# A change to a kernel

A Trainium2 kernel in raw Bass. Each change is traced through the code before it is run; then its result is given, and at the end why.

## The inputs

From the reference program:

~~~python
D_MODEL = 2048
BATCH = 1
SEQ = 256
DEPTH = 1
DEC_BATCH = 8
DEC_SEQ = 1
PAST_LEN = 1024
PAGE_SIZE = 128
A_HEADS = 8
A_DH = 128
A_W = A_HEADS * A_DH
MOBA_BLOCK = 256
MOBA_TOPK = 3
MOBA_Q_CHUNK = 32
T5_BUCKETS = 32
T5_MAX_DIST = 128
R_HEADS = 4
R_DK = 256
R_DV = 256
R_KW = R_HEADS * R_DK
R_VW = R_HEADS * R_DV
RET_CHUNK = 128
RET_ROPE_BASE = 10000.0
M_HEADS = 4
M_DH = 256
M_W = M_HEADS * M_DH
N_MEM = 256
D_FF = 5632
EPS = 1e-6
NEG_INF = -1e30
IN_SECTIONS = (A_W, A_W, A_W, R_KW, R_KW, R_VW, R_VW, M_W)
SPLIT_POINTS = tuple(int(s) for s in np.cumsum(IN_SECTIONS)[:-1])
IN_COLS = int(sum(IN_SECTIONS))
kernel_name = "hybrid_moba_retention_memory_decoder_step"
_drawn_inputs = setup_inputs
def setup_inputs(seed: int = 0) -> dict:
    key = jax.random.key(seed)
    ks = iter(jax.random.split(key, 48))
    n_pages = PAST_LEN // PAGE_SIZE
    used = DEC_BATCH * n_pages
    n_pool = used + used // 4
    def nrm(shape, scale):
        return jax.random.normal(next(ks), shape, jnp.float32) * scale
    def gain(shape):
        return 1.0 + nrm(shape, 0.05)
    page_table = jax.random.permutation(next(ks), n_pool)[:used].reshape(DEC_BATCH, n_pages).astype(jnp.int32)
    return {
        "x_prompt": nrm((BATCH, SEQ, D_MODEL), 1.0),
        "x_sample": nrm((DEC_BATCH, DEC_SEQ, D_MODEL), 1.0),
        "mem_prompt": nrm((BATCH, N_MEM, D_MODEL), 1.0),
        "cache_k": nrm((DEPTH, n_pool, PAGE_SIZE, A_HEADS, A_DH), 1.0),
        "cache_v": nrm((DEPTH, n_pool, PAGE_SIZE, A_HEADS, A_DH), 1.0),
        "cache_mem_k": nrm((DEPTH, DEC_BATCH, N_MEM, M_HEADS, M_DH), 1.0),
        "cache_mem_v": nrm((DEPTH, DEC_BATCH, N_MEM, M_HEADS, M_DH), 1.0),
        "state_ret": nrm((DEPTH, DEC_BATCH, R_HEADS, R_DK, R_DV), 0.1),
        "page_table": page_table,
        "t5_table": nrm((T5_BUCKETS, A_HEADS), 0.5),
        "ffn1_norm": gain((DEPTH, D_MODEL)),
        "ffn1_w1": nrm((DEPTH, D_MODEL, D_FF), D_MODEL ** -0.5),
        "ffn1_w3": nrm((DEPTH, D_MODEL, D_FF), D_MODEL ** -0.5),
        "ffn1_w2": nrm((DEPTH, D_FF, D_MODEL), D_FF ** -0.5),
        "mix_norm": gain((DEPTH, D_MODEL)),
        "mem_norm": gain((DEPTH, D_MODEL)),
        "w_in": nrm((DEPTH, D_MODEL, IN_COLS), D_MODEL ** -0.5),
        "w_mem_kv": nrm((DEPTH, D_MODEL, 2 * M_W), D_MODEL ** -0.5),
        "w_gate": nrm((DEPTH, D_MODEL, 3 * D_MODEL), D_MODEL ** -0.5),
        "b_gate": nrm((DEPTH, 3 * D_MODEL), 0.1),
        "w_br_moba": nrm((DEPTH, A_W, D_MODEL), A_W ** -0.5),
        "w_br_ret": nrm((DEPTH, R_VW, D_MODEL), R_VW ** -0.5),
        "w_br_mem": nrm((DEPTH, M_W, D_MODEL), M_W ** -0.5),
        "w_out": nrm((DEPTH, D_MODEL, D_MODEL), D_MODEL ** -0.5),
        "ffn2_norm": gain((DEPTH, D_MODEL)),
        "ffn2_w1": nrm((DEPTH, D_MODEL, D_FF), D_MODEL ** -0.5),
        "ffn2_w3": nrm((DEPTH, D_MODEL, D_FF), D_MODEL ** -0.5),
        "ffn2_w2": nrm((DEPTH, D_FF, D_MODEL), D_FF ** -0.5),
        "final_norm": gain((D_MODEL,)),
    }
def setup_inputs(seed=0):
    import zlib
    import numpy as np
    out = dict(_drawn_inputs(seed))
    spreads = {}
    factors = {'b_gate': 4.43, 'ffn2_norm': 3.003}
    for name, (base, spread) in spreads.items():
        noise = np.random.default_rng([zlib.crc32(name.encode()), seed]).standard_normal(out[name].shape)
        drawn = base * np.exp(spread * noise) if base else spread * noise
        out[name] = jnp.asarray(drawn.astype(out[name].dtype))
    for name, factor in factors.items():
        out[name] = (out[name] * factor).astype(out[name].dtype)
    return out
~~~

## The kernel

This version passes the check below. Parts that the changes do not touch are left out, as marked.

~~~python
import numpy as np
import concourse.bass as bass
import concourse.mybir as mybir
F32 = mybir.dt.float32
F32R = mybir.dt.float32r
I32 = mybir.dt.int32
ALU = mybir.AluOpType
ACT = mybir.ActivationFunctionType
AX = mybir.AxisListType
P = 128
D_MODEL, SEQ, DEC, PAST, PAGE = 2048, 256, 8, 1024, 128
A_HEADS, A_DH, MOBA_BLOCK, MOBA_TOPK, T5_BUCKETS, T5_MAX_DIST = 8, 128, 256, 3, 32, 128
# ... lines 13 to 17 left out
KT = D_MODEL // P
BT = BR_W // P
UK, UC = 8, 256
# ... lines 21 to 46 left out
def constants():
# ... lines 48 to 59 left out
    return {
        "ident": np.eye(P, dtype=np.float32),
# ... lines 62 to 68 left out
def build(nc, d, o, sem, PS, block):
    base = -(-nc.sbuf_base // 64) * 64
    def at(name, shape, offset, dt=F32):
        return nc.alloc_sbuf_tensor_at(name, [P, *shape], dt, offset=base + offset)
    ROWT = N * 4
    T8 = BT * ROWT
    A_X = 0
    A_H = A_X + KT * ROWT
    A_HID = A_H + 2 * KT * ROWT
    A_RAW = A_HID + 2 * HID * ROWT
    A_SPLIT = A_RAW + 4 * UK * UC * 4
    A_EV = A_SPLIT + 4 * UK * UC * 4
    A_SMALL = A_EV + 8 * ROWT
    A_MID = A_SMALL + 2656
# ... lines 83 to 86 left out
    D0 = M_S + 2048
    D1 = D0 + 8192
    D2 = D1 + 8192
    M_END = D2 + 4352
    assert M_END + 256 <= nc.sbuf_usable_end - base
    xT = at("xT", [KT, N], A_X)
    hH = at("hH", [KT, N], A_H, F32R)
    hL = at("hL", [KT, N], A_H + KT * ROWT, F32R)
    hidH = at("hidH", [HID, N], A_HID, F32R)
    hidL = at("hidL", [HID, N], A_HID + HID * ROWT, F32R)
    gH = at("gH", [KT, N], A_HID, F32R)
    gL = at("gL", [KT, N], A_HID + KT * ROWT, F32R)
    hid2H = at("hid2H", [HID, N], A_H, F32R)
    hid2L = at("hid2L", [HID, N], A_H + HID * ROWT, F32R)
    raw = at("raw", [4, UK, UC], A_RAW)
    splitH = at("splitH", [2, UK, UC], A_SPLIT, F32R)
    splitL = at("splitL", [2, UK, UC], A_SPLIT + 2 * UK * UC * 4, F32R)
    EV = at("EV", [8, N], A_EV)
    off = A_SMALL
    def small(name, shape, dt=F32):
        nonlocal off
        t = at(name, shape, off, dt)
        off += -(-int(np.prod(shape)) * 4 // 32) * 32
        assert off <= A_MID
        return t
    ident = small("ident_s", [P])
    ones = small("ones", [P])
    gT = small("gT", [P])
    A_RINV = off
    rinv = small("rinv", [N])
    bias0 = small("bias0", [A_HEADS])
    MX = small("MX", [2, 2, 2])
# ... lines 119 to 125 stand in the diff
    mtok = at("mtok", [2, D_MODEL], A_MID)
    xtok = at("xtok", [2, D_MODEL], A_MID + 16384)
    stok = at("stok", [D_MODEL], A_MID + 32768)
    diag = at("diag", [3, P], A_MID + 40960)
    tsum = at("tsum", [4, 8], A_MID + 40960 + 1536)
    rmem = at("rmem", [N_MEM], D2)
    junk = at("junk", [D_MODEL], A_EV)
    memH = at("memH", [KT, N_MEM], A_HID, F32R)
    memL = at("memL", [KT, N_MEM], A_HID + KT * N_MEM * 4, F32R)
    yT = at("yT", [KT, N], A_HID)
# ... lines 136 to 142 stand in the diff
    T5 = A_MID + 32768
    t5w = at("t5w", [A_HEADS], T5)
    bkp = at("bkp", [SEQ], T5 + 64)
    bkd = at("bkd", [PAST], T5 + 1088)
    t5row = at("t5row", [2 * SEQ], T5 + 5184)
    biasD0 = at("biasD0", [NPAGES * A_HEADS], T5 + 7232)
    ring = at("ring", [RING, BR_W], M_RING)
    normX = at("normX", [KT, N], M_RING)
    qB = at("qB", [2, BR_W], M_QB)
    qM = at("qM", [BR_W], D2)
    S_A = at("S_A", [DEC, NPAGES, A_HEADS], M_S)
    S_M = at("S_M", [DEC, 2, M_HEADS], M_END)
    own = at("own", [BT, DEC], A_RINV)
    vaS = at("vaS", [BT, DEC], A_RINV + 256)
    ptab = at("ptab", [DEC * NPAGES], A_RINV + 512, I32)
    grS = at("grS", [BT, DEC], A_RINV + 768)
    qaT = at("qaT", [BT, N], D0)
    rows_qa = at("rows_qa", [BR_W], D0 + T8)
    cosT = at("cosT", [N], A_EV + 4 * ROWT)
    sinT = at("sinT", [N], A_EV + 5 * ROWT)
    kdecay = at("kdecay_s", [R_HEADS, 2], D2 + 3 * ROWT)
    krT = at("krT", [BT, N], H1)
    vrT = at("vrT", [BT, N], H2)
    qrT = at("qrT", [BT, N], H0)
    grT = at("grT", [BT, N], H3)
    krTok = at("krTok", [2, BR_W], A_X)
    vrTok = at("vrTok", [2, BR_W], A_X + 8192)
    rows_vr = at("rows_vr", [BR_W], D0)
    st = at("st", [2, 2, R_DV], D0 + 4096)
    decay = at("decay_s", [R_HEADS, SEQ + P], D1)
    sqR = at("sqR", [2, 2, SEQ], H2)
# ... lines 174 to 178 left out
    vB = at("vB", [2, BR_W], A_EV)
# ... lines 180 to 188 left out
    rowsS = at("rowsS", [BR_W], D2)
    rows_va = at("rows_va", [BR_W], D0)
    accT = at("accT", [KT, N], A_X)
# ... lines 192 to 197 left out
    orow = at("orow", [2, 2, P], A_EV + 4 * ROWT)
# ... lines 199 to 203 left out
    bias = at("bias", [2, 2, SEQ], D2)
    biasD = at("biasD", [NPAGES, A_HEADS], D2 + 4096)
    gateA = at("gateA", [KT, N], H2)
    mgH = at("mgH", [KT, N], H2, F32R)
    mgL = at("mgL", [KT, N], M_RING, F32R)
    def dec_tiles(kind, where, S, pages, heads):
        t = {"S": S, "L": at(f"{kind}_L", [DEC, pages, heads], where)}
        g = where + DEC * pages * heads * 4
        for k, n in enumerate(("mp", "mx", "se", "rd", "om", "eo", "t", "x1")):
# ... lines 213 to 224 left out
    DM = dec_tiles("M", D2, S_M, 2, M_HEADS)
    scratch = {n: nc.dram_tensor(f"scratch_{n}", list(s), F32, kind="Internal").ap() for n, s in {
        "t5": (A_HEADS, P, 2 * SEQ), "qa": (DEC, BR_W), "vr": (DEC, BR_W), "qm": (DEC, BR_W), "biasD": (P, NPAGES * A_HEADS),
        "mkT": (P, BT * N_MEM), "mv": (N_MEM, BR_W), "x": (P, KT * N), "qaT": (P, BT * N), "kaT": (P, BT * N),
# ... lines 229 to 236 left out
    gain_turned, gain_set, mem_turned, mem_hi, mem_lo = map(sem, (
        "gain_turned", "gain_set", "mem_turned", "mem_hi", "mem_lo"))
# ... lines 239 to 241 left out
    y_made, y_turned, y_out, y_r, y_scaled, y_scaled2, y_sent = map(sem, (
        "y_made", "y_turned", "y_out", "y_r", "y_scaled", "y_scaled2", "y_sent"))
    dve_link = sem("dve_link")
    warm = at("warm", [8], D2 + 3 * ROWT + 64)
    gain2_in = sem("gain2_in")
    mem_in = [sem(f"mem_in{g}") for g in range(4)]
    x_in = [sem(f"x_in{g}") for g in range(3)]
    gain_in, ident_in, rot_in, kdecay_in, decay_in, t5_in, pt_in = map(sem, (
        "gain_in", "ident_in", "rot_in", "kdecay_in", "decay_in", "t5_in", "pt_in"))
# ... lines 251 to 278 left out
    def wait_count(eng, s, n):
        if not (isinstance(n, int) and n <= 0):
            eng.wait_ge(s, n)
# ... lines 282 to 314 left out
    def sp_wide(sp, B, W, col, steps=(0, 1)):
        for c in steps:
            for u in range(4):
                sp_wide_unit(sp, B, W, col, c, u)
    def sp_ffn(sp, B0, w1, w3, w2):
        B = B0
        for t0, n in FFN_BLOCKS:
            with sp.Fori(0, n // 4) as i:
                for c in range(2):
                    for u in range(4):
                        W = w1 if u < 2 else w3
# ... lines 326 to 342 left out
    def sp_mid_unit(sp, T):
        B, c, u, nk, _ = mid(T)
        col, rows = 512 * c + UC * (u // 2), slice((u % 2) * nk * P, (u % 2 + 1) * nk * P)
        if T < T_GATE:
            col += BR_W * IN_SECTION[IN_ORDER[T // 8]]
            W = d["w_in"]
        elif in_gates(T):
            name, section, _ = BRANCHES[(T - T_GATE) // 32]
            col = UC * ((T - T_GATE) % 32 // 4)
            if u < 2:
                W = d["w_gate"]
                col += section * D_MODEL
            else:
                W = d[name]
        elif T < T_PROJ:
            W = d["w_gate"]
            col += BR_W * ((T - T_PROJ) // 8 + 2)
        elif T < T_OUT:
            W = d["w_br_moba"]
            col += BR_W * ((T - T_PROJ) // 8)
        else:
            W = d["w_out"]
# ... lines 365 to 371 left out
    def act_split(act, B, c, u, nk=UK, gate=False):
# ... lines 373 to 376 left out
        nc.scalar.activation(splitH[:, s, tiles, :], raw[:, u, 0:nk, :], ACT.Copy).then_inc(hi_ready, 1)
# ... lines 378 to 405 left out
    def pe_unit(pe, B, c, u, rhs, tiles, n, start, stop, gate=False):
# ... lines 407 to 409 left out
        for m in range(2):
            out = PS[:, 2 * (u // 2) + m, 0:n]
            for j, k in enumerate(tiles):
# ... lines 413 to 462 left out
    def pe_ffn(pe, B0, which, first, sums):
        h, hid = FFN_H[which], FFN_HID[which]
        B, steps = B0, which * FFN_UPS
        for blk, (_, n) in enumerate(FFN_BLOCKS):
# ... lines 467 to 496 left out
    def pe_sums(pe, q):
        pe.wait_ge(sq_added, 6 * q + 6)
        pe.wait_ge(sq_ready, 8 * q + 8)
        for k in range(4):
            last = nc.tensor.matmul(PS[:, 4, 0:N], ones[:, :], EV[:, 6 + k, :] if k < 2 else squares(7)[:, k - 2, :],
# ... lines 502 to 555 left out
        act_squares(act, q, p)
    def act_h_hi(act, g, p):
        hH = NORMED[g][0]
        for k in (2 * p, 2 * p + 1):
            last = nc.scalar.activation(hH[:, k, :], xT[:, k, :], ACT.Copy, scale=gT[:, g + k:g + k + 1])
        last.then_inc(h_hi, 1)
    def dve_h_lo(dve, q, g, p):
        hH, hL = NORMED[g]
        dve.wait_ge(h_hi, 8 * q + p + 1)
        for k in (2 * p, 2 * p + 1):
            last = nc.vector.scalar_tensor_tensor(hL[:, k, :], xT[:, k, :], gT[:, g + k:g + k + 1],
                                                  hH[:, k, :].bitcast(F32), ALU.mult, ALU.subtract)
        last.then_inc(h_ready, 1)
    def act_next_h(act, q, g, i):
        def evac(B, c, pr):
            act_h_pair(act, q - 1, g, 4 * i + 2 * c + pr, B, c, pr)
        return evac
    def dve_next_h(dve, q, g, i, add):
        def evac(B, c, pr):
            p = 4 * i + 2 * c + pr
            add(B, c, pr)
            if p:
                dve_h_lo(dve, q, g, p - 1)
                dve_add_squares(dve, q - 1, p - 1)
        return evac
    def act_y_pair(act, p, B, c, pr):
        act.wait_ge(pair_free[pr], 2 * B + c + 1)
        for k in (2 * p, 2 * p + 1):
            last = nc.scalar.activation(yT[:, k, :], xT[:, k, :], ACT.Copy, scale=gT[:, G_FINAL + k:G_FINAL + k + 1])
        last.then_inc(y_made, 1)
        act_squares(act, 2, p)
    def act_y_out(act, p):
# ... lines 588 to 594 stand in the diff
            dve_add_squares(dve, 2, 4 * i + 2 * c + pr - 1)
            add(B, c, pr)
        return evac
# ... lines 598 to 615 stand in the diff
        if not rest:
            pe.wait_ge(sq_added, 18)
        else:
            pe.wait_ge(sq_ready, 24)
        for k in range(2):
            sq = squares(7)[:, k, :] if rest else EV[:, 6 + k, :]
            for tt, (c0, n) in enumerate(((0, P), (P, P), (SEQ, DEC))):
                last = nc.tensor.matmul(PS[0:n, 4, tt:tt + 1], sq[:, c0:c0 + n], ones[:, 0:1],
                                        start=not rest and k == 0 and tt == 0, stop=rest and k == 1,
                                        skip_group_check=True)
        if rest:
# ... lines 627 to 634 stand in the diff
        B, ups, downs = B0, which * FFN_UPS, which * 8 * len(FFN_BLOCKS)
        on_act = split is act_split
        up = ffn_evac_act if on_act else lambda eng, up0, i: ffn_evac_dve(eng, up0, i, FFN_HID[which])
        for blk, (_, n) in enumerate(FFN_BLOCKS):
            if blk == 0:
                split_body(split, eng, B, up(eng, ups, 0), between=first)
            with eng.Fori(1 if blk == 0 else 0, n // 4) as i:
                split_body(split, eng, i + B, up(eng, ups, i))
            B += n // 4
            ups += n // 2
            for i in range(2):
                if blk < 2:
                    evac = nothing if on_act else down_evac_dve(eng, downs, i)
                else:
                    evac = last_evac(i, downs)
                split_body(split, eng, B + i, evac, last=which == 1 and blk == 2 and i == 1,
                           between=last_between(i) if blk == 2 and i == 1 else nothing)
            downs += 8
            B += 2
    def refine(link, y, m, t):
        link(nc.vector.tensor_tensor(t, y, y, ALU.mult))
        link(nc.vector.scalar_tensor_tensor(t, t, -0.5, m, ALU.mult, ALU.mult))
        link(nc.vector.scalar_tensor_tensor(y, t, 1.5, y, ALU.add, ALU.mult))
    def dve_mean(dve, q):
        dve.wait_ge(sq_used, q + 1)
        nc.vector.tensor_scalar(rs[:, :], PS[:, 4, 0:N], 1.0 / D_MODEL, EPS, ALU.mult, ALU.add).then_inc(ms_ready, 1)
    def act_root(act, q):
        act.wait_ge(ms_ready, q + 1)
        nc.scalar.activation(rt[:, :], rs[:, :], ACT.Sqrt).then_inc(sqrt_ready, 1)
    def dve_rinv(dve, link, q):
        dve.wait_ge(sqrt_ready, q + 1)
        link(nc.vector.reciprocal(rinv[:, :], rt[:, :]))
# ... lines 667 to 677 stand in the diff
                pe.wait_ge(gain_set, 1)
            for k in range(2):
                for tt in range(2):
                    last = nc.tensor.transpose(PS[:, j, k * N_MEM + tt * P:k * N_MEM + (tt + 1) * P],
                                               mtok[:, tt, (2 * j + k) * P:(2 * j + k + 1) * P], ident[:, :])
            last.then_inc(mem_turned, 1)
    def act_mem_hi(act, j):
        act.wait_ge(mem_turned, j + 1)
        for k in range(2):
            g = G_MEM + 2 * j + k
            last = nc.scalar.activation(memH[:, 2 * j + k, :], PS[:, j, k * N_MEM:(k + 1) * N_MEM], ACT.Copy,
                                        scale=gT[:, g:g + 1])
        last.then_inc(mem_hi, 1)
    def dve_mem_lo(dve, j):
        dve.wait_ge(mem_hi, j + 1)
        for k in range(2):
            g = G_MEM + 2 * j + k
            last = nc.vector.scalar_tensor_tensor(memL[:, 2 * j + k, :], PS[:, j, k * N_MEM:(k + 1) * N_MEM],
                                                  gT[:, g:g + 1], memH[:, 2 * j + k, :].bitcast(F32),
                                                  ALU.mult, ALU.subtract)
        last.then_inc(mem_lo, 1)
    def pe_mem_needed(pe, slot):
        if slot < 2:
            pe.wait_ge(mem_lo, 4 * (slot + 1))
    def pe_x_samples(pe):
        pe.wait_ge(x_in[2], 16)
        pe.wait_ge(mem_lo, 8)
        for k in range(KT):
            last = nc.tensor.transpose(PS[:, 4, k * DEC:(k + 1) * DEC], stok[0:DEC, k * P:(k + 1) * P],
                                       ident[0:DEC, 0:DEC])
        last.then_inc(x_turned, 1)
    def x_bank(j):
# ... lines 710 to 715 stand in the diff
            for tt in range(2):
                last = nc.tensor.transpose(PS[:, x_bank(j), k * SEQ + tt * P:k * SEQ + (tt + 1) * P],
                                           xtok[:, tt, (2 * j + k) * P:(2 * j + k + 1) * P], ident[:, :])
        last.then_inc(x_turned, 1)
    def act_x_samples(act):
        act.wait_ge(x_turned, 1)
        nc.scalar.activation(xT[:, :, SEQ:N], PS[:, 4, 0:KT * DEC].rearrange("p (a c) -> p a c", a=KT),
                             ACT.Copy).then_inc(x_copied, 1)
    def act_x_pair(act, j):
        act.wait_ge(x_turned, 2 + j)
        nc.scalar.activation(xT[:, 2 * j:2 * j + 2, 0:SEQ], PS[:, x_bank(j), :].rearrange("p (a c) -> p a c", a=2),
                             ACT.Copy).then_inc(x_copied, 1)
    def act_tok_squares(act, tok, rows, col, after):
        act.wait_ge(*after)
        nc.scalar.activation(junk[0:rows, :], tok, ACT.Square, accum_out=tsum[0:rows, 0, col:col + 1]).then_inc(tok_sq, 1)
        act.wait_ge(tok_sq, col + 1)
    def dve_tok_mean(dve, n, c0, c1):
        dve.wait_ge(tok_sq, c1)
        nc.vector.tensor_scalar(tsum[:, 1, c0:c1], tsum[:, 0, c0:c1], 1.0 / D_MODEL, EPS, ALU.mult,
                                ALU.add).then_inc(tok_ms, 1)
    def act_tok_root(act, n, c0, c1):
        act.wait_ge(tok_ms, n + 1)
        nc.scalar.activation(tsum[:, 2, c0:c1], tsum[:, 1, c0:c1], ACT.Sqrt).then_inc(tok_sqrt, 1)
    def dve_tok_diag(dve, link, n, c0, c1):
        dve.wait_ge(tok_sqrt, n + 1)
        if n:
            dve.wait_ge(tok_ps, n)
        link(nc.vector.reciprocal(tsum[:, 3, c0:c1], tsum[:, 2, c0:c1]))
        refine(link, tsum[:, 3, c0:c1], tsum[:, 1, c0:c1], tsum[:, 2, c0:c1])
        for col in range(c0, c1):
            last = nc.vector.tensor_scalar(diag[:, col - c0, :], ident[:, :], tsum[:, 3, col:col + 1], None, ALU.mult)
        last.then_inc(tok_diag, 1)
    def pe_tok_rows(pe, n, bank, widths):
        pe.wait_ge(tok_diag, n + 1)
        for a, width in enumerate(widths):
            last = nc.tensor.matmul(PS[:, bank, a * P:a * P + width], ones[0:width, :], diag[0:width, a, 0:width],
                                    start=a == 0, stop=True, skip_group_check=True)
        last.then_inc(tok_ps, 1)
    def dve_tok_rows(dve, n, bank, out, width):
        dve.wait_ge(tok_ps, n + 1)
        nc.vector.tensor_copy(out, PS[:, bank, 0:width]).then_inc(tok_r, 1)
        dve.wait_ge(tok_r, n + 1)
    def kv_group(q):
        return mkT0, mkTok, q % 2, q // 2
    def pe_kv_turn(pe, q):
        src, _, tt, g = kv_group(q)
        pe.wait_ge(pair_free[1], g + 1)
        pe.wait_ge(x_copied, 9)
        pe.wait_ge(tok_r, 2)
        for k in range(4):
            last = nc.tensor.transpose(PS[:, 4 + q % 4, k * P:(k + 1) * P], src[:, 4 * g + k, tt * P:(tt + 1) * P],
                                       ident[:, :])
        last.then_inc(kv_turned, 1)
    def act_kv_turn(act, q):
        _, dest, tt, g = kv_group(q)
        act.wait_ge(kv_turned, q + 1)
        nc.scalar.activation(dest[:, tt, g * 512:(g + 1) * 512], PS[:, 4 + q % 4, :], ACT.Copy).then_inc(kv_out, 1)
    def pe_start_between(pe):
        def between(slot):
# ... lines 775 to 780 stand in the diff
                for j in range(3):
                    pe_x_pair(pe, j)
            if slot == 4:
                for j in range(3, 6):
                    pe_x_pair(pe, j)
            if slot == 6:
                pe_x_pair(pe, 6)
                pe_x_pair(pe, 7)
            if slot == 7:
                pe.wait_ge(x_copied, 7)
                pe_tok_rows(pe, 1, 7, (P, P, DEC))
        return between
    def pe_t5(pe):
        pe.wait_ge(t5_in, 48)
        pe.wait_ge(kv_out, 4)
        nc.tensor.matmul(PS[0:A_HEADS, 5, 0:SEQ], t5w[0:T5_BUCKETS, :], bkp[0:T5_BUCKETS, :], start=True, stop=True)
        for g in range(NPAGES):
            nc.tensor.matmul(PS[:, 4, A_HEADS * g:A_HEADS * (g + 1)], bkd[0:T5_BUCKETS, g * P:(g + 1) * P],
                             t5w[0:T5_BUCKETS, :], start=True, stop=True)
        nc.tensor.matmul(PS[:, 4, 64:64 + A_HEADS], ones[0:1, :], t5w[0:1, :],
                         start=True, stop=True).then_inc(t5_ps, 1)
    def dve_t5(dve):
        dve.wait_ge(t5_ps, 1)
        nc.vector.memset(t5row[0:A_HEADS, SEQ:2 * SEQ], NEG_INF)
        nc.vector.tensor_copy(biasD0[:, :], PS[:, 4, 0:64])
        nc.vector.tensor_copy(bias0[:, :], PS[:, 4, 64:64 + A_HEADS])
        nc.vector.tensor_copy(t5row[0:A_HEADS, 0:SEQ], PS[0:A_HEADS, 5, 0:SEQ]).then_inc(t5_ready, 1)
    def pe_first_between(pe):
        def between(slot):
            if slot == 7:
                pe_t5(pe)
        return between
    def dve_first_between(dve):
        def between(slot):
            if slot == 7:
                dve_t5(dve)
        return between
# ... lines 818 to 823 stand in the diff
            if slot == 3:
                act.wait_ge(x_in[0], 16)
                act_tok_squares(act, xtok[:, 0, :], P, 2, (x_in[1], 16))
                act_tok_squares(act, xtok[:, 1, :], P, 3, (x_in[1], 16))
                act_tok_squares(act, stok[0:DEC, :], DEC, 4, (x_in[2], 16))
            if slot == 4:
                for j in range(3, 6):
                    act_x_pair(act, j)
                act_tok_root(act, 1, 2, 5)
            if slot == 5:
                act.wait_ge(x_copied, 4)
                for p in range(3):
                    act_h_hi(act, G_FFN1, p)
            if slot == 6:
                act_x_pair(act, 6)
                act_x_pair(act, 7)
                act.wait_ge(x_copied, 9)
                for p in range(3, 8):
                    act_h_hi(act, G_FFN1, p)
        return between
    def dve_start_between(dve, link):
        def between(slot):
            if slot == 0:
                dve_tok_rows(dve, 0, 4, rmem[:, :], N_MEM)
            if slot == 4:
                dve_tok_mean(dve, 1, 2, 5)
            if slot == 5:
                dve_tok_diag(dve, link, 1, 2, 5)
                for p in range(3):
                    dve_h_lo(dve, 0, G_FFN1, p)
            if slot == 6:
                for p in range(3, 8):
                    dve_h_lo(dve, 0, G_FFN1, p)
# ... lines 857 to 887 left out
    def act_norm_hi(act, g):
        act.wait_ge(norm_x, g + 1)
        nc.scalar.activation(gH[:, 4 * g:4 * g + 4, :], normX[:, 4 * g:4 * g + 4, :], ACT.Copy).then_inc(norm_hi, 1)
    def dve_norm_x(dve, g):
        for k in range(4 * g, 4 * g + 4):
            last = nc.vector.scalar_tensor_tensor(normX[:, k, :], xT[:, k, :], gT[:, G_MIX + k:G_MIX + k + 1],
# ... lines 894 to 911 left out
    def pe_turn(pe, name):
# ... lines 913 to 921 left out
        for k in range(4):
            if len(name) == 3:
                last = nc.tensor.transpose(PS[0:DEC, 6 + q % 2, k * P:(k + 1) * P], src[:, 4 * g + k, SEQ:N], ident[:, :])
            else:
                tt = int(name[2])
                last = nc.tensor.transpose(PS[:, 6 + q % 2, k * P:(k + 1) * P],
                                           src[:, 4 * g + k, tt * P:(tt + 1) * P], ident[:, :])
        last.then_inc(turned, 1)
    def act_turn(act, name):
        q, g = TURNS.index(name), int(name[-1])
        act.wait_ge(turned, q + 1)
        if len(name) == 3:
            nc.scalar.activation(TURN_ROW[name[:2]][0:DEC, g * 512:(g + 1) * 512], PS[0:DEC, 6 + q % 2, :],
                                 ACT.Copy).then_inc(turn_out, 1)
            return
        tt = int(name[2])
        if name[:2] == "kr":
            for h in (2 * g, 2 * g + 1):
                last = nc.scalar.activation(krTok[:, tt, h * R_DK:(h + 1) * R_DK],
                                            PS[:, 6 + q % 2, (h % 2) * R_DK:(h % 2 + 1) * R_DK], ACT.Copy,
                                            scale=kdecay[:, h, tt:tt + 1])
        else:
            last = nc.scalar.activation(TURN_TOK[name[:2]][:, tt, g * 512:(g + 1) * 512], PS[:, 6 + q % 2, :], ACT.Copy)
# ... lines 945 to 977 left out
    def copy_evac(act, T):
# ... lines 979 to 991 left out
        nc.scalar.activation(dst[:, 4 * c + 2 * pr:4 * c + 2 * pr + 2, :], pair(pr),
                             ACT.Silu if name == "gr" else ACT.Copy).then_inc(pair_free[pr], 1)
# ... lines 994 to 1027 left out
    def ret_squares(pe, h):
        pe.wait_ge(o_sq, h + 1)
        pe.wait_ge(s_out, h + 1)
        for et in range(2):
            last = nc.tensor.matmul(PS[:, 7, 0:SEQ], ones[:, :], sqR[:, h % 2, et, :], start=et == 0, stop=et == 1)
# ... lines 1033 to 1035 left out
    def act_ret_squares(act, h):
# ... lines 1037 to 1043 left out
        nc.scalar.activation(st[:, h % 2, :, :], two(PS[:, 7, :]), ACT.Copy).then_inc(s_out, 1)
    def act_ret_root(act, h):
        act.wait_ge(r_var, h + 1)
        wait_count(act, r_scaled, h - 1)
        nc.scalar.activation(rt[:, 0:SEQ], rs[:, 0:SEQ], ACT.Sqrt).then_inc(r_sqrt, 1)
    def act_ret_hi(act, h):
        act.wait_ge(r_scaled, h + 1)
        nc.scalar.activation(orH[:, 2 * h:2 * h + 2, 0:SEQ], retT[:, 2 * h:2 * h + 2, 0:SEQ], ACT.Copy).then_inc(r_hi, 1)
# ... lines 1052 to 1098 left out
    def act_chunk(act, i):
        k = i % CHUNKS
        act.wait_ge(s_in[k], 16 * (i // CHUNKS + 1))
        for h in range(R_HEADS):
            last = nc.scalar.activation(chunk[k][:, h, :], chunk[k][:, h, :], ACT.Copy, scale=GAMMA[h])
# ... lines 1104 to 1140 left out
    def act_row_copy(act, n):
# ... lines 1142 to 1146 left out
        nc.scalar.activation(row_tile(n)[:, n % 2, :, :], two(PS[:, 4, 0:2 * P]), ACT.Copy).then_inc(row_sb, 1)
    def pe_row_turn(pe, n):
# ... lines 1149 to 1152 left out
        for et in range(2):
            last = nc.tensor.transpose(PS[:, turn_bank(n), et * P:(et + 1) * P], row_tile(n)[:, n % 2, et, :], ident[:, :])
# ... lines 1155 to 1172 left out
    def pe_samp(pe):
        pe.wait_ge(o_sq, R_HEADS + 1)
        for et in range(2):
            last = nc.tensor.matmul(PS[:, 5, 0:R_HEADS * DEC], ones[:, :], orS2[:, et:BT:2, :], start=et == 0, stop=et == 1)
# ... lines 1177 to 1180 left out
    def act_samp_root(act):
        act.wait_ge(r_var, R_HEADS + 1)
        nc.scalar.activation(RT_, RV, ACT.Sqrt).then_inc(r_sqrt, 1)
# ... lines 1184 to 1209 left out
    def uses():
# ... lines 1211 to 1216 left out
        for b, T in enumerate(MEM_AT):
# ... lines 1218 to 1226 left out
    PAGE_NO = {page: n for n, page in enumerate(PAGES)}
# ... lines 1228 to 1233 left out
    for j, (kind, b) in enumerate(QUERIES):
# ... lines 1235 to 1275 left out
        heads, S = (A_HEADS, S_A) if kind == "A" else (M_HEADS, S_M)
# ... lines 1277 to 1315 left out
    def att_turn(pe, K, h):
# ... lines 1317 to 1324 left out
        for it in range(2):
            for jt in range(K.keys(it) // P):
                last = nc.tensor.transpose(PS[:, 6, jt * SEQ + it * P:jt * SEQ + (it + 1) * P],
                                           sqb[:, q % 2, it, jt * P:(jt + 1) * P], ident[:, :])
# ... lines 1329 to 1383 left out
    def act_att_turn(act, K, h):
# ... lines 1385 to 1390 left out
        if K.causal:
            nc.scalar.activation(attb[:, q % 2, 0, :], PS[:, 6, 0:SEQ], ACT.Copy)
            last = nc.scalar.activation(attb[:, q % 2, 1, P:SEQ], PS[:, 6, SEQ + P:2 * SEQ], ACT.Copy)
        else:
            last = nc.scalar.activation(attb[:, q % 2, :, :], two(PS[:, 6, :]), ACT.Copy)
# ... lines 1396 to 1398 left out
    def act_att_hi(act, K, h):
        act.wait_ge(a_o, K.q0 + h + 1)
        nc.scalar.activation(K.oH[:, K.et * h:K.et * (h + 1), 0:SEQ], att_o(K, h), ACT.Copy).then_inc(a_hi, 1)
# ... lines 1402 to 1412 left out
    def pe_gate_sums(pe):
# ... lines 1414 to 1416 left out
        nc.tensor.matmul(PS[:, 5, 0:DEC * A_HEADS], ones[:, :], own[:, :, :].rearrange("p h b -> p (h b)"),
                         start=True, stop=True)
        nc.tensor.matmul(PS[:, 7, 0:DEC * NPAGES * A_HEADS], ones[:, :], S_A[:, :, :, :].rearrange("p b g h -> p (b g h)"),
# ... lines 1420 to 1445 left out
        S, L = t["S"], t["L"]
# ... lines 1447 to 1484 left out
        last = nc.scalar.activation(K.t["L"][:, :, :, :], K.t["L"][:, :, :, :], ACT.Exp)
# ... lines 1486 to 1494 left out
    def pe_prob_sums(pe, K):
        pe.wait_ge(d_sb, K.q + 1)
        nc.tensor.matmul(PS[:, sum_bank(K), 2 * P:2 * P + DEC * K.heads], ones[:, :],
# ... lines 1498 to 1547 left out
    def sigmoids(act, dst, t0, tile, section, pr):
        for m in range(2):
            g = G_BIAS + KT * section + tile + m
            last = nc.scalar.activation(dst[:, t0 + m, :], PS[:, 2 * pr + m, 0:N], ACT.Sigmoid, bias=gT[:, g:g + 1])
# ... lines 1552 to 1596 left out
    def last_proj_act(act, T):
        _, _, _, p, tiles = last_proj(T)
        act.wait_ge(merge_step, DEC + p + 1)
        nc.scalar.activation(mgH[:, tiles, :], accT[:, tiles, :], ACT.Copy).then_inc(mg_hi, 1)
# ... lines 1601 to 1704 left out
    def act_evac(act, T):
        if T >= T_OUT:
            B, c, u, _, _ = mid(T)
            act_h_pair(act, 1, G_FFN2, (T - T_OUT) // 2, B, c, u // 2)
# ... lines 1709 to 1716 left out
    def act_side(act, T, values):
# ... lines 1718 to 1742 left out
        if T == 42:
            act.wait_ge(pair_free[1], 2 * body_of("gr") + 2)
            nc.scalar.activation(grS[:, :, :], grT[:, :, SEQ:N], ACT.Copy)
        if T == 63:
            act.wait_ge(pair_free[1], 2 * body_of("va") + 2)
            nc.scalar.activation(vaS[:, :, :], vaT[:, :, SEQ:N], ACT.Copy)
# ... lines 1749 to 1764 left out
    def dve_evac(dve, T):
        if T >= T_OUT:
# ... lines 1767 to 1771 left out
            if p:
                dve_h_lo(dve, 2, G_FFN2, p - 1)
# ... lines 1774 to 1785 left out
    def dve_side(dve, link, T, keys, values):
# ... lines 1787 to 1865 left out
        if T == T_END - 1:
            dve_h_lo(dve, 2, G_FFN2, 7)
# ... lines 1868 to 1890 left out
    def pool_step(pool, T):
# ... lines 1892 to 1932 left out
            pool.dma_start(mkT[:, :, 0:N_MEM], scratch["mkT"].rearrange("p (a c) -> p a c", a=BT)).then_inc(mk_in, 16)
            pool.dma_start(o["v_prompt"].rearrange("(t p) c -> p t c", p=P), tokS[:, :, :]).then_inc(v_sent, 16)
            pool.dma_start(scratch["va"].rearrange("(t p) c -> p t c", p=P), tokS[:, :, :]).then_inc(v_sent, 16)
        if T == 82:
            pool_maxima(pool, DKM)
        if T == 89:
            pool.wait_ge(a_o, M_HEADS)
            pool.wait_ge(v_sent, 48)
            pool.dma_start(vaTok[:, :, :], scratch["va"].rearrange("(t p) c -> p t c", p=P)).then_inc(va_in, 16)
        if T == 101:
            pool.wait_ge(m_done, 1)
            pool.dma_start(biasD[:, :, :].rearrange("p g h -> p (g h)"), scratch["biasD"]).then_inc(biasD_in, 16)
            bias_rows(pool, 0)
            bias_rows(pool, 1)
        if T == 102:
            pool.wait_ge(unit_used, 8 * (B_GATE + 4))
            pool.wait_ge(qa_kept, 32)
            pool.wait_ge(k_sent, 48)
            pool.dma_start(qaR[:, :, :].rearrange("p a c -> p (a c)"), scratch["qaT"]).then_inc(qk_in, 16)
            pool.dma_start(kaR[:, :, :].rearrange("p a c -> p (a c)"), scratch["kaT"]).then_inc(qk_in, 16)
        if T == 107:
            pool_maxima(pool, DKA)
        for h in range(2, A_HEADS):
            if T == MOBA + 3 * (h - 1) + 6:
                pool.wait_ge(a_p, M_HEADS + h - 1)
                bias_rows(pool, h)
        for p in range(2):
            if T == T_PROJ + 14 + 8 * p:
                pool.wait_ge(x_kept, 16)
                pool.wait_ge(mg_lo, 4 * p + 4)
                pool.dma_start(xT[:, 8 * p:8 * p + 8, :].rearrange("p a c -> p (a c)"),
# ... lines 1964 to 1973 stand in the diff
            sp_mid_unit(sp, T)
            sp_side(sp, T)
        sp_ffn(sp, B_FFN2, d["ffn2_w1"], d["ffn2_w3"], d["ffn2_w2"])
        sp.wait_ge(y_scaled, 1)
        sp.dma_start(o["y_prompt"][0:P, :], ytok[:, 0, :]).then_inc(y_sent, 16)
        sp.wait_ge(y_scaled, 2)
        sp.dma_start(o["y_sample"], ystok[0:DEC, :]).then_inc(y_sent, 16)
        sp.wait_ge(y_sent, 48)
# ... lines 1982 to 1990 stand in the diff
        pool.dma_start(t5w[0:T5_BUCKETS, :], d["t5_table"]).then_inc(t5_in, 16)
        pool.dma_start(bkp[0:T5_BUCKETS, :], d["bucket_prompt"]).then_inc(t5_in, 16)
        pool.dma_start(bkd[0:T5_BUCKETS, :], d["bucket_decode"]).then_inc(t5_in, 16)
        pool.wait_ge(kv_out, 4)
        pool.wait_ge(pair_free[0], 4)
        pool.wait_ge(pair_free[1], 4)
        pool.dma_start(o["mem_k_prompt"].rearrange("(t p) c -> p t c", p=P), mkTok[:, :, :]).then_inc(stored, 16)
        pool.dma_start(o["mem_v_prompt"].rearrange("(t p) c -> p t c", p=P), mvTok0[:, :, :]).then_inc(stored, 16)
        pool.dma_start(scratch["mv"].rearrange("(t p) c -> p t c", p=P), mvTok0[:, :, :]).then_inc(stored, 16)
        pool.dma_start(scratch["mkT"], mkT0[:, :, :].rearrange("p a c -> p (a c)")).then_inc(stored, 16)
        pool.wait_ge(t5_ready, 1)
        pool.dma_start(scratch["t5row"], t5row[0:A_HEADS, :]).then_inc(t5_kept, 16)
        pool.wait_ge(t5_kept, 16)
        pool.dma_start(scratch["t5"], scratch["t5row"].unsqueeze(1).to_broadcast([A_HEADS, P, 2 * SEQ])
                       ).then_inc(stored, 16)
        pool.dma_start(scratch["biasD"], biasD0[:, :]).then_inc(stored, 16)
        pool.wait_ge(stored, 96)
        pool.dma_start(kdecay[:, :, :], d["kdecay"]).then_inc(kdecay_in, 16)
        pool.wait_ge(pair_free[0], 2 * B_IN)
        pool.wait_ge(pair_free[1], 2 * B_IN)
        pool.wait_ge(sq_used, 1)
        pool.dma_start(cosT[:, :], d["cos"]).then_inc(rot_in, 16)
        pool.dma_start(sinT[:, :], d["sin"]).then_inc(rot_in, 16)
        pool.dma_start(scratch["x"], xT[:, :, :].rearrange("p a c -> p (a c)")).then_inc(x_kept, 16)
        for T in range(T_END):
            pool_pages(pool, T)
            pool_step(pool, T)
        for p in range(2):
            pool.wait_ge(st_sent[p], 32)
            pool.wait_ge(x_back[p], 16)
        pool.wait_ge(k_sent, 48)
        pool.wait_ge(v_sent, 48)
    @block.tensor
    def _(pe):
        pe_start(pe)
        pe.wait_ge(ones_set, 2)
        pe_wide(pe, 0, (memH, memL), N_MEM, need=lambda slot: pe_mem_needed(pe, slot), between=pe_start_between(pe))
        pe_values(pe, 1, kv_turn_between(pe_kv_turn, pe, (3, 4, 5, 6)))
        pe_ffn(pe, B_FFN1, 0, pe_first_between(pe), nothing)
        values = 0
        for T in range(T_END):
            pe_mid_unit(pe, T)
            values = pe_side(pe, T, values)
        pe_ffn(pe, B_FFN2, 1, pe_last_sum(pe, 1), pe_y_between(pe))
        pe_y_sums(pe, False)
        pe_y(pe, 7)
# ... lines 2037 to 2052 stand in the diff
        act_split(act, 0, 0, 0)
        for j in range(4, 8):
            act_mem_hi(act, j)
        act_split(act, 0, 0, 1)
        for g in range(3):
            act.wait_ge(mem_in[g], 16)
        act_tok_squares(act, mtok[:, 0, :], P, 0, (mem_in[3], 16))
        act_tok_squares(act, mtok[:, 1, :], P, 1, (mem_in[3], 16))
        act_tok_root(act, 0, 0, 2)
        split_body(act_split, act, 0, nothing, between=act_start_between(act))
        split_body(act_split, act, 1, nothing, between=kv_turn_between(act_kv_turn, act, (3, 4, 5, 6)))
        split_ffn(act_split, act, B_FFN1, 0, nothing,
                  lambda i, downs: act_next_h(act, 1, G_MIX, i))
        values = 0
        for T in range(T_END):
            act_split(act, *mid(T + 2))
            if T % 2:
                act_evac(act, T)
            values = act_side(act, T, values)
        split_ffn(act_split, act, B_FFN2, 1, act_root_between(act, 1), lambda i, downs: act_y(act, i))
        act_y_out(act, 7)
        act.wait_ge(ms_ready, 3)
        nc.scalar.activation(ysum[:, 1, :], ysum[:, 0, :], ACT.Sqrt).then_inc(sqrt_ready, 1)
        act.wait_ge(y_out, 8)
        act.wait_ge(y_r, 1)
        nc.scalar.activation(ytok[:, 1, :], ytok[:, 1, :], ACT.Copy, scale=ysum[:, 2, 1:2]).then_inc(y_scaled2, 1)
        act.wait_ge(y_scaled2, 1)
        act.dma_start(o["y_prompt"][P:SEQ, :], ytok[:, 1, :]).then_inc(y_sent, 16)
        all_chunks_back(act, range(CHUNKS))
    @block.vector
    def _(dve):
        link = Link(dve, dve_link)
# ... lines 2085 to 2094 left out
        split_ffn(dve_split, dve, B_FFN1, 0, dve_first_between(dve), lambda i, downs: dve_next_h(
            dve, 1, G_MIX, i, down_evac_dve(dve, downs, i)), lambda i: dve_last_lo_between(dve, 1, G_MIX))
# ... lines 2097 to 2112 left out
        dve.wait_ge(y_out, 8)
        nc.vector.tensor_scalar(ytok[:, 0, :], ytok[:, 0, :], ysum[:, 2, 0:1], None, ALU.mult).then_inc(y_scaled, 1)
        nc.vector.tensor_scalar(ystok[0:DEC, :], ystok[0:DEC, :], ysum[0:DEC, 2, 2:3], None, ALU.mult
                                ).then_inc(y_scaled, 1)
_INS = {
    "x_prompt": (SEQ, D_MODEL), "x_sample": (DEC, D_MODEL), "mem_prompt": (N_MEM, D_MODEL),
# ... lines 2119 to 2121 left out
    "ffn1_norm": (D_MODEL,), "ffn1_w1": (D_MODEL, D_FF), "ffn1_w3": (D_MODEL, D_FF), "ffn1_w2": (D_FF, D_MODEL),
    "mix_norm": (D_MODEL,), "mem_norm": (D_MODEL,), "w_in": (D_MODEL, 8 * BR_W), "w_mem_kv": (D_MODEL, 2 * BR_W),
    "w_gate": (D_MODEL, 3 * D_MODEL), "b_gate": (3 * D_MODEL,), "w_br_moba": (BR_W, D_MODEL),
    "w_br_ret": (BR_W, D_MODEL), "w_br_mem": (BR_W, D_MODEL), "w_out": (D_MODEL, D_MODEL),
    "ffn2_norm": (D_MODEL,), "ffn2_w1": (D_MODEL, D_FF), "ffn2_w3": (D_MODEL, D_FF), "ffn2_w2": (D_FF, D_MODEL),
    "final_norm": (D_MODEL,),
# ... lines 2128 to 2148 left out
        PS = ctx.enter_context(nc.psum_tensor("PS", [P, 8, 512], F32))
# ... lines 2150 to 2153 left out
~~~

## The check

Each version is built for the chip and then run in the instruction-level simulator with its race detector on. The run must end, and the outputs must be finite and agree with the reference within bounds. A version can fail by a data race, a semaphore race, a deadlock, NaN or inf, wrong values, a read of memory that it has not written, or a refusal by the build. The simulator fills memory that was never written with NaN and refuses most reads of bytes that still belong to an earlier tile.

## Change 1, to the kernel above

~~~diff
--- before.py
+++ after.py
@@ -119,7 +119,7 @@
     rs = at("rs", [N], D2)
     rt = at("rt", [N], D2 + ROWT)
     ry = at("ry", [N], D2 + 2 * ROWT)
-    G_FFN1, G_MIX, G_MEM, G_FFN2, G_FINAL, G_BIAS = 0, 16, 32, 48, 64, 80
+    G_FFN1, G_MIX, G_FFN2, G_FINAL, G_BIAS, G_MEM = 0, 16, 32, 48, 64, 112
     NORMED = {G_FFN1: (hH, hL), G_MIX: (hH, hL), G_FFN2: (gH, gL)}
     FFN_H = ((hH, hL), (gH, gL))
     FFN_HID = ((hidH, hidL), (hid2H, hid2L))
@@ -136,7 +136,8 @@
     ytok = at("ytok", [2, D_MODEL], A_MID)
     ystok = at("ystok", [D_MODEL], A_MID + 16384)
     ysum = at("ysum", [4, 4], A_MID + 24576)
-    grow = at("grow", [P], A_EV)
+    grow = at("grow", [P], D2 + ROWT)
+    growM = at("growM", [P], D2 + ROWT + 512)
     mkT0 = at("mkT0", [BT, N_MEM], A_MID)
     mkTok = at("mkTok", [2, BR_W], A_MID + 16384)
     mvTok0 = at("mvTok0", [2, BR_W], A_MID + 24576)
@@ -588,7 +589,7 @@
         act.wait_ge(y_turned, p + 1)
         nc.scalar.activation(ytok[:, :, 2 * p * P:2 * (p + 1) * P], PS[:, 5 + p % 2, :].rearrange(
             "p (a c) -> p a c", a=2), ACT.Copy)
-        nc.scalar.activation(ystok[0:DEC, 2 * p * P:2 * (p + 1) * P], PS[0:DEC, 7, 0:2 * P],
+        nc.scalar.activation(ystok[0:DEC, 2 * p * P:2 * (p + 1) * P], PS[0:DEC, 7, p % 2 * 2 * P:(p % 2 + 1) * 2 * P],
                              ACT.Copy).then_inc(y_out, 1)
     def dve_y_add(dve, add, i):
         def evac(B, c, pr):
@@ -598,18 +599,22 @@
     def act_y(act, i):
         def evac(B, c, pr):
             p = 4 * i + 2 * c + pr
+            if p == 0:
+                nc.scalar.activation(warm[:, 0:1], ones[:, 0:1], ACT.Sqrt)
+            if p == 7:
+                act_y_out(act, 6)
             act_y_pair(act, p, B, c, pr)
-            if p:
+            if 0 < p < 7:
                 act_y_out(act, p - 1)
         return evac
     def pe_y(pe, p):
         pe.wait_ge(y_made, p + 1)
-        wait_count(pe, y_out, p)
+        wait_count(pe, y_out, p - 1)
         for k in range(2):
             for tt in range(2):
                 nc.tensor.transpose(PS[:, 5 + p % 2, (2 * tt + k) * P:(2 * tt + k + 1) * P],
                                     yT[:, 2 * p + k, tt * P:(tt + 1) * P], ident[:, :])
-            last = nc.tensor.transpose(PS[0:DEC, 7, k * P:(k + 1) * P],
+            last = nc.tensor.transpose(PS[0:DEC, 7, (2 * (p % 2) + k) * P:(2 * (p % 2) + k + 1) * P],
                                        yT[:, 2 * p + k, SEQ:N], ident[:, :])
         last.then_inc(y_turned, 1)
     def pe_y_sums(pe, rest):
@@ -627,8 +632,10 @@
             last.then_inc(sq_used, 1)
     def pe_y_between(pe):
         def between(slot):
-            if slot % 2 and slot >= 3:
+            if slot % 2 and 3 <= slot < 15:
                 pe_y(pe, slot // 2 - 1)
+            if slot == 14:
+                pe_y(pe, 6)
         return between
     FFN_UPS = 2 * sum(n // 4 for _, n in FFN_BLOCKS)
     def split_ffn(split, eng, B0, which, first, last_evac, last_between=lambda i: nothing):
@@ -667,11 +674,9 @@
         refine(link, rinv[:, :], rs[:, :], rt[:, :])
     def pe_start(pe):
         pe.wait_ge(ident_in, 16)
+        pe.wait_ge(gain_in, 16)
+        nc.tensor.transpose(PS[:, 7, 0:KT], growM[0:KT, :], ident[0:KT, 0:KT]).then_inc(gain_turned, 1)
         for j in range(8):
-            if j == 2:
-                pe.wait_ge(gain_in, 32)
-                pe.wait_ge(gain2_in, 64)
-                nc.tensor.transpose(PS[:, 7, 0:P], grow[:, :], ident[:, :]).then_inc(gain_turned, 1)
             if j % 2 == 0:
                 pe.wait_ge(mem_in[j // 2], 16)
             if j == 7:
@@ -710,6 +715,8 @@
         return 5 + j % 3
     def pe_x_pair(pe, j):
         pe.wait_ge(x_in[j // 4], 16)
+        if j == 2:
+            pe.wait_ge(gain_set, 2)
         if j >= 3:
             pe.wait_ge(x_copied, 1 + j - 2)
         for k in range(2):
@@ -775,6 +782,9 @@
             if slot == 1:
                 pe.wait_ge(mem_lo, 8)
                 pe_tok_rows(pe, 0, 4, (P, P))
+                pe.wait_ge(gain2_in, 80)
+                nc.tensor.transpose(PS[:, 7, 0:G_MEM], grow[0:G_MEM, :], ident[0:G_MEM, 0:G_MEM]
+                                    ).then_inc(gain_turned, 1)
             if slot == 2:
                 pe.wait_ge(tok_r, 1)
                 pe_x_samples(pe)
@@ -818,6 +828,9 @@
     def act_start_between(act):
         def between(slot):
             if slot == 2:
+                act.wait_ge(gain_turned, 2)
+                nc.scalar.activation(gT[:, 0:G_MEM], PS[:, 7, 0:G_MEM], ACT.Copy).then_inc(gain_set, 1)
+                act.wait_ge(gain_set, 2)
                 act_x_samples(act)
                 for j in range(3):
                     act_x_pair(act, j)
@@ -1964,10 +1977,14 @@
                                scratch["x"][:, 8 * p * N:8 * (p + 1) * N]).then_inc(x_back[p], 16)
     @block.sync
     def _(sp):
+        sp.dma_start(growM[0:KT, :], d["mem_norm"].rearrange("(k p) -> k p", p=P)).then_inc(gain_in, 16)
         sp.dma_start(ident[:, :], d["ident"]).then_inc(ident_in, 16)
-        for k, name in enumerate(("ffn1_norm", "mix_norm")):
-            sp.dma_start(grow[KT * k:KT * (k + 1), :], d[name].rearrange("(k p) -> k p", p=P)).then_inc(gain_in, 16)
-        sp_wide(sp, 0, d["w_mem_kv"], 0)
+        sp_wide(sp, 0, d["w_mem_kv"], 0, (0,))
+        x = d["x_prompt"].rearrange("(t p) c -> p t c", p=P)
+        for g in range(2):
+            sp.dma_start(xtok[:, :, 1024 * g:1024 * (g + 1)], x[:, :, 1024 * g:1024 * (g + 1)]).then_inc(x_in[g], 16)
+        sp.dma_start(stok[0:DEC, :], d["x_sample"]).then_inc(x_in[2], 16)
+        sp_wide(sp, 0, d["w_mem_kv"], 0, (1,))
         sp_values(sp, 1, d["w_mem_kv"], BR_W)
         sp_ffn(sp, B_FFN1, d["ffn1_w1"], d["ffn1_w3"], d["ffn1_w2"])
         for T in range(T_END):
@@ -1982,9 +1999,9 @@
     @block.gpsimd
     def _(pool):
         nc.gpsimd.memset(ones[:, :], 1.0).then_inc(ones_set, 1)
-        for k, name in ((2, "mem_norm"), (3, "ffn2_norm"), (4, "final_norm")):
+        for k, name in enumerate(("ffn1_norm", "mix_norm", "ffn2_norm", "final_norm")):
             pool.dma_start(grow[KT * k:KT * (k + 1), :], d[name].rearrange("(k p) -> k p", p=P)).then_inc(gain2_in, 16)
-        pool.dma_start(grow[G_BIAS:P, :], d["b_gate"].rearrange("(k p) -> k p", p=P)).then_inc(gain2_in, 16)
+        pool.dma_start(grow[G_BIAS:G_MEM, :], d["b_gate"].rearrange("(k p) -> k p", p=P)).then_inc(gain2_in, 16)
         nc.gpsimd.memset(tsum[:, :, :], 1.0).then_inc(ones_set, 1)
         pool.wait_ge(x_copied, 9)
         pool.wait_ge(tok_r, 2)
@@ -2037,16 +2054,13 @@
         pe_y_sums(pe, True)
     @block.scalar
     def _(act):
-        mem, x = (d[name].rearrange("(t p) c -> p t c", p=P) for name in ("mem_prompt", "x_prompt"))
+        mem = d["mem_prompt"].rearrange("(t p) c -> p t c", p=P)
         for g in range(4):
             act.dma_start(mtok[:, :, 512 * g:512 * (g + 1)], mem[:, :, 512 * g:512 * (g + 1)]).then_inc(mem_in[g], 16)
         act.wait_ge(ones_set, 2)
         nc.scalar.activation(warm[:, 0:1], ones[:, 0:1], ACT.Copy)
         act.wait_ge(gain_turned, 1)
-        for g in range(2):
-            act.dma_start(xtok[:, :, 1024 * g:1024 * (g + 1)], x[:, :, 1024 * g:1024 * (g + 1)]).then_inc(x_in[g], 16)
-        act.dma_start(stok[0:DEC, :], d["x_sample"]).then_inc(x_in[2], 16)
-        nc.scalar.activation(gT[:, :], PS[:, 7, 0:P], ACT.Copy).then_inc(gain_set, 1)
+        nc.scalar.activation(gT[:, G_MEM:P], PS[:, 7, 0:KT], ACT.Copy).then_inc(gain_set, 1)
         act.wait_ge(gain_set, 1)
         for j in range(4):
             act_mem_hi(act, j)
~~~

### Trace

1. The hunks, in order.
- Gain columns are renumbered: G_FFN2=32, G_FINAL=48, G_BIAS=64, G_MEM=112.
- `grow` moves from A_EV to D2+ROWT; `growM` is new at D2+ROWT+512.
- `act_y_out` reads bank 7 at half p%2.
- `act_y` gains a Sqrt into `warm` at p=0, and does `act_y_out(6)` before pair 7.
- `pe_y` waits y_out >= p-1 instead of p, and writes half p%2 of bank 7.
- `pe_y_between` moves pe_y(6) from slot 15 to slot 14.
- `pe_start` transposes growM into bank 7 at once.
- `pe_x_pair` waits gain_set 2 at j=2.
- PE slot 1 transposes grow into bank 7; Act slot 2 copies it into gT[:, 0:112].
- SP issues growM, ident and the x loads; Pool issues the other gains (gain2_in 80); Act drops the x loads and copies only gT[:, 112:128].

2. Gain numbering. Pool enumerates ffn1, mix, ffn2, final into rows 0, 16, 32, 48, and b_gate into `grow[G_BIAS:G_MEM, :]`, 48 rows, which is 3*2048/128. Each agrees with its constant. mem_norm has 16 rows in growM, and its transpose lands in PS[:, 7, 0:16], copied to gT[:, 112:128]. Five DMAs of 16 give 80, one gives gain_in 16. The counts agree.

3. Placement. N=264, so ROWT=1056. `grow` occupies D2+1056..1568 and `growM` D2+1568..2080, inside the bytes of `rt`, which ends at D2+2112. `rmem` occupies D2..D2+1024 and does not touch them. `junk` is at A_EV, where the old `grow` lay; the second transpose now comes late enough that the move matters, and it is clear of junk. The first printed writer of `rt` is the root of a sum that follows use of h, hence after gT is set. No overlap appears.

4. First gain transpose. `pe.wait_ge(ident_in, 16)` and `pe.wait_ge(gain_in, 16)` cover both operands, and K=16 matches `ident[0:KT, 0:KT]`. Could the mem transpose of j=7 overwrite bank 7 early? `pe.wait_ge(gain_set, 1)` at j=7 follows Act's copy. Act waits gain_turned 1, needs only ones_set 2 beforehand, and has already issued the mem loads, so there is no cycle.

5. Second gain transpose. PE slot 1 waits mem_lo 8, so the readers of bank 7 for j=7 have finished, then gain2_in 80. Act slot 2 waits gain_turned 2, copies, and waits gain_set 2 before going on. PE slot 2 runs x samples in bank 4 and pairs 0, 1, 2 in banks 5, 6, 7; pair 2 waits gain_set 2. Is there a deadlock between that wait and Act waiting on x_turned? Act's gain copy comes before act_x_samples and its own wait, gain_turned 2, is met by PE slot 1. It closes. The ffn1 gains are first used at Act slot 5, after gain_set 2; DVE reaches them through h_hi.

6. The x loads on SP. xtok and stok start at A_MID+16384 and A_MID+32768, untouched before, while mtok ends at A_MID+16384. They stand between c=0 and c=1 of the wide units, ahead of any waits for unit reuse. x_in[0..2] each still receive 16, and every reader waits on its own. Pool's later t5 loads into the stok bytes still wait x_copied 9 and tok_r 2. It closes.

7. Sqrt into `warm` at p=0. `ones` is still read by pe_y_sums, so its data is alive. `warm` at D2+3232 lies within the old `bias` tile, whose attention users finished before the output projection that feeds this FFN. The operand is legal.

8. Tail counts. Slots 3, 5, ..., 13 give pe_y(0..5); slot 14 gives pe_y(6); the call after the FFN gives pe_y(7). Act at p=1..6 does y_pair(p), then y_out(p-1). At p=7 it does y_out(6), then y_pair(7); y_out(7) comes after the body. y_out reaches 8. Could Act at p=7 stall PE? y_out(6) needs y_turned 7, which needs y_made 7 and y_out 5, both available from p<=6. The splits of slots 14 and 15 must precede the evacuation of their pair. No cycle is seen, though split_body is left out.

9. Bytes in the tail. For p=0, 1, 6, 7 the main banks are 5, 6, 5, 6, and the bank 7 columns are 0:256, 256:512, 0:256, 256:512. Act's slice `p % 2 * 2 * P` gives the same columns. pe_y(p) reuses the bytes of p-2, and y_out >= p-1 means y_out(0..p-2) are complete. At byte level the reuse is ordered.

10. Banks in the tail. Does the new wait also order the two halves of bank 7? At p=1, PE waits y_made 2 and a y_out count of 0, which wait_count skips. Act signals y_made 2 inside act_y_pair(1) and only then runs `act_y_out(act, p - 1)` for 0, reading PS[0:8, 7, 0:256]. PE may meanwhile write PS[0:8, 7, 256:512]. Both are bank 7, partitions 0 to 7, one quadrant. The Trainium skill's PSUM page says that a TensorE write and a ScalarE read in one bank and quadrant collide even at disjoint columns, and that the guard must be per bank.

11. Does another wait order them? At p=6, PE in slot 14 waits y_made 7 and y_out 5. y_out 5 covers y_out(0..4). y_out(5) follows y_made 7 on Act, after the squares, and reads bank 7 columns 256:512 while pe_y(6) writes columns 0:256. DVE's wait through the squares is met before y_out(5) begins. With splits two units ahead, as in `mid(T + 2)`, the split of slot 14 precedes that evacuation. Nothing printed makes PE wait for y_out(5). The old wait on y_out p covered it. At p=7 the new order puts y_out(6) before y_made 8, so that trip closes; trips 1 to 6 do not.

12. Weighing. The start-up changes, gain layout and counts close. The open fault is bank 7, shared by PE writes for p and Act reads for p-1 with no ordering for p=1..6; the values would be right by address. The forecast is a PSUM bank conflict; the remaining doubt is whether the checker flags disjoint columns within a bank.

Verdict before the run: it fails with a data race (chance of passing: 35 in 100).

### Result

The version failed with a data race.

~~~text
PsumBankConflict: PSUM bank conflict (core 0): PE WRITE(PS) and the earlier Activation READ(PS) both use PSUM bank 7, partitions 0-31, and nothing orders them: the earlier instruction is Activation instruction #894 and engine PE is only synchronized with Activation instructions through #891.
Prior Instruction I-22736 : ACT Activation out=[dt.float32@ystok_83_set:[[2048, 8], [1, 256]]] in=[dt.float32@PS_set+3584:[[4096, 8], [1, 256]], 0, 1, 0] func=ActivationFunctionType.Copy  update:S[y_out]++1
Current Instruction I-20262 :  PE Matmult out=[dt.float32@PS_set+3840:[[4096, 8], [1, 128]]] in=[dt.float32@ident_s_63_set:[[128, 128], [1, 128]], dt.float32@yT_81_set+784:[[4224, 128], [1, 8]]] start_tensor_calc=True stop_tensor_calc=True is_transpose=True tile_size=(128, 32) tile_position=(0, 0) 
~~~

## Trying a fix

Step 10 found it: the write at PS+3840 from yT+784 (k=2) is `pe_y(1)`; the read at PS+3584 is `act_y_out(0)`, instruction #894, beyond #891. The sample transposes alone need `y_out` >= p; banks 5 and 6 alternate, so their transposes may keep p - 1.

~~~diff
--- before.py
+++ after.py
@@ -615,4 +615,6 @@
                 nc.tensor.transpose(PS[:, 5 + p % 2, (2 * tt + k) * P:(2 * tt + k + 1) * P],
                                     yT[:, 2 * p + k, tt * P:(tt + 1) * P], ident[:, :])
+        wait_count(pe, y_out, p)
+        for k in range(2):
             last = nc.tensor.transpose(PS[0:DEC, 7, (2 * (p % 2) + k) * P:(2 * (p % 2) + k + 1) * P],
                                        yT[:, 2 * p + k, SEQ:N], ident[:, :])
~~~

The prompt transposes still wait for p - 1, and every bank 7 write now follows `y_out(p - 1)`. For p from 1 to 6 Act reaches that copy right after pair p and its squares, needing only `y_turned` p. For p = 7 it comes before `y_made` 8. Totals are unchanged. The risk is a left-out wait in `act_squares` that closes a cycle at slot 14, or another fault not yet reached; both seem small. Chance of passing: 87 in 100.

The patched version passed the check.

The run bears out the cause: with `wait_count(pe, y_out, p)` before the sample transposes the check passes; the patched version was not run on a chip. The patch cures the fault. It gives up overlapping these transposes with the previous sample copy, so the column halves no longer buy any; those into banks 5 and 6 keep the relaxed wait. Copying p - 1 before pair p in `act_y`, as p = 7 does, would also order them; that version was not run.

## Why change 1 failed

PSUM is guarded by bank and 32-partition quadrant, not by columns: the Trainium skill's PSUM page says so, and the message counts bank and partitions. Before the change the wait for p copies in `pe_y` put each bank 7 write after the previous read. A chip would be harmed if the accesses overlap: the page reports `PSUM_COLLISION` and mostly wrong data for colliding readers (not run).

The trace in hindsight. The forecast was right. Step 10 decided it: it named the trip, the skipped wait and the two halves that the message reports. The result settles step 12's doubt: the checker does flag disjoint columns in one bank. Step 11's further trips, 2 to 6, follow from the same lines, but no message shows them, since the first one stops at p=1; the patched version has the wait for all of them. Step 6's "ahead of any waits for unit reuse" and step 8's split order rest on left-out lines, and step 11 leans on that split order and on the squares. The patched version's pass found no cycle at slot 14.

To carry over. When a change gives one PSUM bank two column halves and relaxes a wait between two of the engines that use it (TensorE, ScalarE or VectorE), check ordering by bank and 32-partition quadrant rather than by bytes, starting with the first trip where the relaxed count becomes zero.
